# Moving the precomputation of the second FFN's first weight operands from the mixer projections into the first FFN's up projection, merged with the output-projection spill

A Trainium2 kernel in Tile, reviewed for correctness before it was run.

## The reference

~~~python
import math
import jax, jax.numpy as jnp
from jax import lax
import numpy as np
D_MODEL = 1024
BATCH = 1
SEQ = 1024
DEPTH = 2
CHUNK = 64
N_MIXERS = 2
MLA_HEADS = 8
MLA_Q_LORA = 512
MLA_KV_LORA = 256
MLA_NOPE = 128
MLA_ROPE = 64
MLA_V = 128
ROPE_THETA = 10000.0
Q_BLOCK = 128
ML_HEADS = 4
ML_DV = D_MODEL // ML_HEADS
ML_DK = ML_DV // 2
D_FF = 2816
CONV_W = 3
EPS = 1e-6
N_MLA_LAYERS = (DEPTH + N_MIXERS - 1) // N_MIXERS
N_ML_LAYERS = DEPTH // N_MIXERS
kernel_name = "hybrid_mla_mlstm_convffn_adaln"
def rms_norm(x, gain=None):
    x32 = x.astype(jnp.float32)
    y = x32 * lax.rsqrt(jnp.mean(x32 * x32, axis=-1, keepdims=True) + EPS)
    if gain is not None:
        y = y * gain.astype(jnp.float32)
    return y.astype(x.dtype)
def rope_tables(positions):
    inv_freq = 1.0 / (ROPE_THETA ** (jnp.arange(0, MLA_ROPE, 2, dtype=jnp.float32) / MLA_ROPE))
    ang = positions.astype(jnp.float32)[..., None] * inv_freq
    return jnp.cos(ang), jnp.sin(ang)
def apply_rope(t, cos, sin):
    t32 = t.astype(jnp.float32)
    t1, t2 = jnp.split(t32, 2, axis=-1)
    out = jnp.concatenate([t1 * cos - t2 * sin, t1 * sin + t2 * cos], axis=-1)
    return out.astype(t.dtype)
def mla_mixer(h, cos, sin, w_in, q_norm, w_q_up, kv_norm, w_kv_up, w_out):
    B, S, _ = h.shape
    proj = h @ w_in
    cq, ckv, k_rope = jnp.split(proj, [MLA_Q_LORA, MLA_Q_LORA + MLA_KV_LORA], axis=-1)
    q = (rms_norm(cq, q_norm) @ w_q_up).reshape(B, S, MLA_HEADS, MLA_NOPE + MLA_ROPE)
    q_nope = q[..., :MLA_NOPE]
    q_rope = apply_rope(q[..., MLA_NOPE:], cos[:, :, None, :], sin[:, :, None, :])
    k_rope = apply_rope(k_rope, cos, sin)
    kv = (rms_norm(ckv, kv_norm) @ w_kv_up).reshape(B, S, MLA_HEADS, MLA_NOPE + MLA_V)
    k_nope, v = kv[..., :MLA_NOPE], kv[..., MLA_NOPE:]
    scale = (MLA_NOPE + MLA_ROPE) ** -0.5
    n_blk = S // Q_BLOCK
    k_chunk = jnp.arange(S) // CHUNK
    def to_blocks(t):
        return t.reshape(B, n_blk, Q_BLOCK, *t.shape[2:]).swapaxes(0, 1)
    def attend(args):
        qn, qr, blk = args
        s = (jnp.einsum('bqhd,bkhd->bhqk', qn, k_nope)
             + jnp.einsum('bqhr,bkr->bhqk', qr, k_rope)).astype(jnp.float32) * scale
        q_chunk = (blk * Q_BLOCK + jnp.arange(Q_BLOCK)) // CHUNK
        allowed = k_chunk[None, :] <= q_chunk[:, None]
        s = jnp.where(allowed, s, -jnp.inf)
        p = jax.nn.softmax(s, axis=-1).astype(v.dtype)
        return jnp.einsum('bhqk,bkhd->bqhd', p, v)
    o = lax.map(attend, (to_blocks(q_nope), to_blocks(q_rope), jnp.arange(n_blk)))
    o = o.swapaxes(0, 1).reshape(B, S, MLA_HEADS * MLA_V)
    return o @ w_out
def mlstm_mixer(h, w_in, b_gates, head_norm, w_out):
    B, S, _ = h.shape
    NC = S // CHUNK
    H = ML_HEADS
    qk_w, v_w = H * ML_DK, H * ML_DV
    proj = h @ w_in
    q, k, v, o, gates = jnp.split(proj, [qk_w, 2 * qk_w, 2 * qk_w + v_w, 2 * qk_w + 2 * v_w], axis=-1)
    gates = gates.astype(jnp.float32) + b_gates.astype(jnp.float32)
    i_pre, f_pre = gates[..., :H], gates[..., H:]
    log_f = jax.nn.log_sigmoid(f_pre)
    def to_chunks(t, d):
        return t.astype(jnp.float32).reshape(B, NC, CHUNK, H, d).transpose(1, 0, 3, 2, 4)
    def gate_chunks(t):
        return t.reshape(B, NC, CHUNK, H).transpose(1, 0, 3, 2)
    qc = to_chunks(q, ML_DK)
    kc = to_chunks(k, ML_DK) * (ML_DK ** -0.5)
    vc = to_chunks(v, ML_DV)
    ic = gate_chunks(i_pre)
    bc = lax.cumsum(gate_chunks(log_f), axis=3)
    causal = jnp.tril(jnp.ones((CHUNK, CHUNK), dtype=bool))
    def step(carry, inp):
        C, n, m = carry
        qt, kt, vt, it, bt = inp
        dmat = jnp.where(causal, bt[..., :, None] - bt[..., None, :] + it[..., None, :], -jnp.inf)
        inter_log = bt + m[..., None]
        m_t = jnp.maximum(inter_log, jnp.max(dmat, axis=-1))
        inter_w = jnp.exp(inter_log - m_t)
        s_mat = jnp.einsum('bhtd,bhsd->bhts', qt, kt) * jnp.exp(dmat - m_t[..., None])
        num = (inter_w[..., None] * jnp.einsum('bhvd,bhtd->bhtv', C, qt)
               + jnp.einsum('bhts,bhsv->bhtv', s_mat, vt))
        den = inter_w * jnp.einsum('bhd,bhtd->bht', n, qt) + jnp.sum(s_mat, axis=-1)
        h_out = num / jnp.maximum(jnp.abs(den), jnp.exp(-m_t))[..., None]
        b_last = bt[..., -1]
        w_log = b_last[..., None] - bt + it
        m_new = jnp.maximum(b_last + m, jnp.max(w_log, axis=-1))
        decay = jnp.exp(b_last + m - m_new)
        ws = jnp.exp(w_log - m_new[..., None])
        C_new = decay[..., None, None] * C + jnp.einsum('bhs,bhsv,bhsd->bhvd', ws, vt, kt)
        n_new = decay[..., None] * n + jnp.einsum('bhs,bhsd->bhd', ws, kt)
        return (C_new, n_new, m_new), h_out
    init = (jnp.zeros((B, H, ML_DV, ML_DK), jnp.float32),
            jnp.zeros((B, H, ML_DK), jnp.float32),
            jnp.zeros((B, H), jnp.float32))
    _, hc = lax.scan(step, init, (qc, kc, vc, ic, bc))
    hs = hc.transpose(1, 0, 3, 2, 4).reshape(B, S, H, ML_DV)
    hs = hs * lax.rsqrt(jnp.mean(hs * hs, axis=-1, keepdims=True) + EPS)
    hs = hs * head_norm.astype(jnp.float32).reshape(H, ML_DV)
    y = hs.reshape(B, S, v_w) * jax.nn.sigmoid(o.astype(jnp.float32))
    return y.astype(h.dtype) @ w_out
def conv_ffn(h, w_up, conv_w, conv_b, w_down):
    a, g = jnp.split(h @ w_up, 2, axis=-1)
    a = lax.conv_general_dilated(a, conv_w[:, None, :], window_strides=(1,),
                                 padding=[(CONV_W - 1, 0)],
                                 dimension_numbers=('NWC', 'WIO', 'NWC'),
                                 feature_group_count=D_FF) + conv_b
    return (jax.nn.gelu(a, approximate=False) * g) @ w_down
def setup_inputs(seed: int = 0) -> dict:
    key = jax.random.key(seed)
    ks = iter(jax.random.split(key, 32))
    D = D_MODEL
    def nrm(shape, fan_in, mult=1.0):
        return jax.random.normal(next(ks), shape, jnp.float32) * (mult * fan_in ** -0.5)
    def gain(shape):
        return 1.0 + 0.02 * jax.random.normal(next(ks), shape, jnp.float32)
    x = jax.random.normal(next(ks), (BATCH, SEQ, D), jnp.float32)
    c = jax.random.normal(next(ks), (BATCH, D), jnp.float32)
    offset = jax.random.randint(next(ks), (BATCH,), 0, 4096, dtype=jnp.int32)
    positions = offset[:, None] + jnp.arange(SEQ, dtype=jnp.int32)[None, :]
    mod_w = nrm((DEPTH, D, 6 * D), D, 0.5)
    mod_b = 0.02 * jax.random.normal(next(ks), (DEPTH, 6 * D), jnp.float32)
    NA = N_MLA_LAYERS
    mla_w_in = nrm((NA, D, MLA_Q_LORA + MLA_KV_LORA + MLA_ROPE), D)
    mla_q_norm = gain((NA, MLA_Q_LORA))
    mla_w_q_up = nrm((NA, MLA_Q_LORA, MLA_HEADS * (MLA_NOPE + MLA_ROPE)), MLA_Q_LORA)
    mla_kv_norm = gain((NA, MLA_KV_LORA))
    mla_w_kv_up = nrm((NA, MLA_KV_LORA, MLA_HEADS * (MLA_NOPE + MLA_V)), MLA_KV_LORA)
    mla_w_out = nrm((NA, MLA_HEADS * MLA_V, D), MLA_HEADS * MLA_V)
    NB = N_ML_LAYERS
    ml_w_in = nrm((NB, D, 2 * ML_HEADS * ML_DK + 2 * ML_HEADS * ML_DV + 2 * ML_HEADS), D)
    i_bias = 0.1 * jax.random.normal(next(ks), (NB, ML_HEADS), jnp.float32)
    f_bias = (jnp.linspace(3.0, 6.0, ML_HEADS, dtype=jnp.float32)[None, :]
              + 0.1 * jax.random.normal(next(ks), (NB, ML_HEADS), jnp.float32))
    ml_b_gates = jnp.concatenate([i_bias, f_bias], axis=-1)
    ml_head_norm = gain((NB, ML_HEADS * ML_DV))
    ml_w_out = nrm((NB, ML_HEADS * ML_DV, D), ML_HEADS * ML_DV)
    ffn_w_up = nrm((DEPTH, D, 2 * D_FF), D)
    ffn_conv_w = nrm((DEPTH, CONV_W, D_FF), CONV_W)
    ffn_conv_b = 0.02 * jax.random.normal(next(ks), (DEPTH, D_FF), jnp.float32)
    ffn_w_down = nrm((DEPTH, D_FF, D), D_FF)
    final_norm = gain((D,))
    return {"x": x, "c": c, "positions": positions,
            "mod_w": mod_w, "mod_b": mod_b,
            "mla_w_in": mla_w_in, "mla_q_norm": mla_q_norm, "mla_w_q_up": mla_w_q_up,
            "mla_kv_norm": mla_kv_norm, "mla_w_kv_up": mla_w_kv_up, "mla_w_out": mla_w_out,
            "ml_w_in": ml_w_in, "ml_b_gates": ml_b_gates, "ml_head_norm": ml_head_norm,
            "ml_w_out": ml_w_out,
            "ffn_w_up": ffn_w_up, "ffn_conv_w": ffn_conv_w, "ffn_conv_b": ffn_conv_b,
            "ffn_w_down": ffn_w_down, "final_norm": final_norm}
def reference(x, c, positions, mod_w, mod_b,
              mla_w_in, mla_q_norm, mla_w_q_up, mla_kv_norm, mla_w_kv_up, mla_w_out,
              ml_w_in, ml_b_gates, ml_head_norm, ml_w_out,
              ffn_w_up, ffn_conv_w, ffn_conv_b, ffn_w_down, final_norm):
    cos, sin = rope_tables(positions)
    c_act = jax.nn.silu(c)
    for i in range(DEPTH):
        mod = c_act @ mod_w[i] + mod_b[i]
        sh_a, sc_a, g_a, sh_f, sc_f, g_f = [t[:, None, :] for t in jnp.split(mod, 6, axis=-1)]
        h = rms_norm(x) * (1 + sc_a) + sh_a
        j = i // N_MIXERS
        if i % N_MIXERS == 0:
            y = mla_mixer(h, cos, sin, mla_w_in[j], mla_q_norm[j], mla_w_q_up[j],
                          mla_kv_norm[j], mla_w_kv_up[j], mla_w_out[j])
        else:
            y = mlstm_mixer(h, ml_w_in[j], ml_b_gates[j], ml_head_norm[j], ml_w_out[j])
        x = x + g_a * y
        h = rms_norm(x) * (1 + sc_f) + sh_f
        x = x + g_f * conv_ffn(h, ffn_w_up[i], ffn_conv_w[i], ffn_conv_b[i], ffn_w_down[i])
    return rms_norm(x, final_norm)
_drawn_inputs = setup_inputs
def setup_inputs(seed=0):
    import zlib
    import numpy as np
    out = dict(_drawn_inputs(seed))
    spreads = {}
    factors = {'mla_q_norm': 8.0,
     'mla_kv_norm': 8.0,
     'ml_head_norm': 47.937,
     'ffn_conv_b': 21.526,
     'final_norm': 8.943}
    for name, (base, spread) in spreads.items():
        noise = np.random.default_rng([zlib.crc32(name.encode()), seed]).standard_normal(out[name].shape)
        drawn = base * np.exp(spread * noise) if base else spread * noise
        out[name] = __import__('jax').numpy.asarray(drawn.astype(out[name].dtype))
    for name, factor in factors.items():
        out[name] = (out[name] * factor).astype(out[name].dtype)
    return out
~~~

## The kernel before

This version passed the check below.

Parts that the change does not touch are left out, as marked.

~~~python
import math
from contextlib import ExitStack
import numpy as np
import concourse.bass as bass
import concourse.tile as tile
from concourse import mybir
from concourse.masks import make_identity
from concourse._compat import with_exitstack
F32 = mybir.dt.float32
F32R = mybir.dt.float32r
I32 = mybir.dt.int32
AF = mybir.ActivationFunctionType
ALU = mybir.AluOpType
AX = mybir.AxisListType
P = 128
D = 1024
S = 1024
KT = D // P
WIN = 832
HS = 512
NH = 8
MH = 4
NC = 8
FT = 22
EPS = 1e-6
QSCALE = (128 + 64) ** -0.5
KSCALE = 128 ** -0.5
NEG = -3.0e38
AFTER_SSQ = 6
EVAC = (7, 9)
INNER = 5
EARLY = 2
DVA = 258
QK1 = 5
SCALE_ACT = ((0, 0), (1, 0), (1, 1))
STEPS = "nspppnspppoooonmooso", "nnsposppooponpmspoopo"
XW = (4, 2)
WARM = 14
W0, W0_RSTD, WF, WF_RSTD = (6, 10), (4, 8), (4, 5), (4, 4)
SHARE = 7
GATES = (2, 20, 24, 28)
MODS = (0,) * 4 + (2,) * 11 + (3,)
BS = 3
K_SSQ, K_ROWS, K_ROPE, K_NORM = 2, 4, 3, 3
ROWS_A = ((),) * 6 + ((0, 1, 2, 3), (4, 5))
ROWS_B = ((6, 7), (), (8, 9, 10, 11), (12, 13, 14), (), (), (), ())
K_SHIFT = 0
AFTER_RSTD = 3
AHEAD, LOOK, RAWS, MRAWS = 4, (7, 5), 5, 2
X_WAIT, X_RSTD = (12, 3), (8, 3)
TURN = 2
XB = (2, 0)
HB = ((4, 3), (1, 5))
_W = [("mb0", 48), ("mb1", 48), ("qn", 4), ("kvn", 2), ("hn", 8), ("fn", 8), ("invf", 1), ("mg", 3), ("gb", 2),
      ("cw0", 66), ("cb0", 22), ("cw1", 66), ("cb1", 22)]
COL = {}
# ... lines 57 to 60 left out
NCOL = _o
COLS = ((0, COL["cw0"]), (COL["cw0"], COL["cw1"]), (COL["cw1"], NCOL))
INVF = [
# ... lines 64 to 69 left out
U_QN, U_QR, U_KV, U_OUT0 = 0, 4, 6, 10
U_MQ, U_MK, U_MV, U_MO, U_MG, U_OUT1 = 0, 4, 8, 16, 24, 25
U_MV0 = (U_MV, U_MV + 1, U_MG)
PAIRS = tuple((U_MQ + i, U_MK + i) for i in range(4)) + ((U_MO, U_MO + 1),)
OG = 2
TWO_PI = 2.0 * math.pi
# ... lines 76 to 78 left out
MAGIC = 1.5 * 2.0 ** 23
PI_IN = 3.1415925
@with_exitstack
def trunk_kernel(ctx: ExitStack, tc: tile.TileContext, xT, pos, c_d, cols_d, mod_w, win, winT, w0, w1, wf, wd, out):
    nc = tc.nc
    PSUM = bass.MemoryType.PSUM
# ... lines 85 to 89 left out
    cst = ctx.enter_context(tc.tile_pool(name="cst", bufs=1))
    blk = ctx.enter_context(tc.tile_pool(name="blk", bufs=1))
    dram = ctx.enter_context(tc.tile_pool(name="dram", bufs=1, space=bass.MemoryType.DRAM))
    psA = ctx.enter_context(tc.tile_pool(name="psA", bufs=4, space=PSUM))
    def phase(name, **kw):
        st = ExitStack()
        p = st.enter_context(tc.tile_pool(name=name, bufs=1, reuse_waits="tile", **kw))
# ... lines 97 to 105 left out
    def block(i, shape, dt, name):
        return blk.tile(shape, dt, tag=f"b{i}", name=nm(name))
    crow = cst.tile([P, D], F32, name="crow")
    nc.sync.dma_start(crow, c_d.broadcast_to([P, D]))
    act.activation(crow, crow, AF.Silu)
    cols = [cst.tile([P, COLS[0][1]], F32, name="cols"), None, None]
    ident = cst.tile([P, P], F32, name="ident")
    make_identity(nc, ident)
    ones = cst.tile([P, 1], F32, name="ones")
    pool.memset(ones, 1.0)
    nhalf = cst.tile([P, 4], F32, name="nhalf")
    pool.memset(nhalf, -0.5)
    modc = [cst.tile([P, 48], F32, name=f"modc{i}") for i in range(2)]
    def col(name, i=0):
        return cols_at(COL[name] + i)
    def cols_at(o, n=1):
        i = next(i for i, (a, b) in enumerate(COLS) if a <= o < b)
        return cols[i][:, o - COLS[i][0]:o - COLS[i][0] + n]
    def load_cols(i, p):
        a, b = COLS[i]
        if i > 0:
            cols[i] = p.tile([P, b - a], F32, name=f"cols{i}")
        nc.sync.dma_start(cols[i], cols_d[:, a:b])
    def mm_tile(name):
        return psA.tile([P, HS], F32, tag="mm", name=nm(name))
    def unit(src, w=1024):
        raw = wp.tile([P, 1024], F32, tag="wraw", bufs=wraws, name=nm("wraw"))[:, 0:w]
        nc.sync.dma_start(raw, src)
        hi = wp.tile([P, 1024], F32R, tag="whi", bufs=wbufs, name=nm("whi"))[:, 0:w]
        lo = wp.tile([P, 1024], F32R, tag="wlo", bufs=wbufs, name=nm("wlo"))[:, 0:w]
        act.activation(hi, raw, AF.Copy)
        dve.tensor_tensor(lo, raw, hi.bitcast(F32), ALU.subtract)
        return hi, lo
    def mm3(ps, ls, rs, first, last, more=False):
        lh, ll = ls
        rh, rl = rs
        pe.matmul(ps, lh, rh, start=first, stop=False, skip_group_check=more)
        pe.matmul(ps[:, 0:rl.shape[-1]], lh, rl, start=False, stop=False, skip_group_check=more)
        pe.matmul(ps, ll, rh, start=False, stop=last, skip_group_check=more)
        turns()
    def turns():
        for e in list(queue):
            e[0] -= 1
            if e[0] == 0:
# ... lines 150 to 160 left out
    queue = []
    def later(n, fn, key):
        queue.append([n, fn, key])
    def need(key):
        while any(e[2] is key for e in queue):
            e = next(e for e in queue if e[2] is key)
            queue.remove(e)
            e[1]()
# ... lines 169 to 181 left out
    class Squares:
        def __init__(self, p, w=HS, share=False, bufs=2, eng=None, pin=False, sqs=2):
            tile_ = lambda tag, n, size=HS: p.tile([P, size], F32, tag=f"{tag}{size}", bufs=n, name=nm(tag))[:, 0:w]
            self.w, self.n, self.share, self.eng, self.pin = w, 0, share, eng or dve, pin
            self.t = tile_("ssq", bufs, w)
            self.sq = lambda: tile_("sq", sqs, w)
            self.more = []
        def keep(self, x):
            sq = self.sq()
            act.activation(sq, x, AF.Square)
            self.more.append(sq)
        def add(self, x, **kw):
            pin = tc.keep_in_program_order if self.pin else lambda i: i
# ... lines 195 to 202 left out
    def rstd_cols(ssq, n, ps=None):
        st = (ps or mm_tile)("st")
        nt = ssq.w // P
        for t in range(nt):
            terms = [ssq.t, *ssq.more]
            for i, v in enumerate(terms):
                pe.matmul(st[:, t:t + 1], v[:, t * P:(t + 1) * P], ones, start=i == 0, stop=i == len(terms) - 1)
        var = cst.tile([P, 4], F32, tag="var", bufs=2, name=nm("var"))
        rstd = cst.tile([P, 4], F32, tag="rstd", bufs=2, name=nm("rstd"))
# ... lines 212 to 215 left out
    def to_rows(rstd, w, ps=None):
# ... lines 217 to 219 left out
        return rb
    def rstd_later(ssq, n, key, then, wait=None, ps=None, turn=AFTER_RSTD):
        def cols_():
            rstd = rstd_cols(ssq, n, ps)
            later(turn, lambda: then(to_rows(rstd, ssq.w, ps)), key)
        later(wait or AFTER_SSQ, cols_, key)
    def norm_k(p, x, rb, l, j, k, hhi, hlo):
        sh = modc[l][:, j * 8 + k:j * 8 + k + 1]
        sc = modc[l][:, (j + 1) * 8 + k:(j + 1) * 8 + k + 1]
        t = p.tile([P, 1024], F32, tag="raw", bufs=RAWS, name=nm("nt"))[:, 0:HS]
# ... lines 230 to 248 left out
    def tab_tile(i, dt, name):
        return pt.tile([P, S], dt, tag=f"t{i}", name=nm(name))
# ... lines 251 to 253 left out
    psS = stS.enter_context(tc.tile_pool(name="psS", bufs=1, space=PSUM, reuse_waits="tile"))
# ... lines 255 to 258 left out
    us = [[(p0w if k < INNER else p0).tile([P, w], F32R, name=f"win{j}{k}") for j, w in (("h", 896), ("l", 768))]
# ... lines 260 to 262 left out
    def small(name):
        return psS.tile([P, HS], F32, tag="sm", bufs=1, name=nm(name))
# ... lines 265 to 292 left out
    def in_acc():
        return [mm_tile("ia") for _ in range(4)] + [psS.tile([P, HS], F32, tag="ia", bufs=3, name=nm("ia"))
                                                    for _ in range(3)]
    def rope_tables(scr):
        Q = S // 4
# ... lines 298 to 315 left out
        cs_d = dram.tile([3, 4, 32, Q], F32, name="csd")
# ... lines 317 to 325 left out
    def x_rows(hf):
        def keep_rb(rb):
            rbs[hf] = p0.tile([P, HS], F32, tag="rbs", bufs=2, name=nm("rbs"))
# ... lines 329 to 341 left out
    rows, shrow, inb = [], None, cst.tile([P, 7], F32, name="inb")
    def load_row():
        r = len(rows)
        if r < KT + 7:
            i = r % 6
            rows.append(tab_tile(i, F32, "row") if i < 4 else p0.tile([P, D], F32, tag=f"row{i}", name=nm("row")))
# ... lines 348 to 489 left out
    psB = stB.enter_context(tc.tile_pool(name="psB", bufs=1, space=PSUM, reuse_waits="tile"))
    o_d = [[dram.tile([P, HS], F32, name=f"od{hf}_{i}") for i in range(NH)] for hf in range(2)]
# ... lines 492 to 540 left out
    qrs = [pa.tile([P, S], F32R, name=f"qr{i}") for i in range(3)]
    def scores(q, kk, qr, hf):
        p = p_a[:, 0:4 * HS].rearrange("p (i s) -> p i s", i=4) if hf == 0 else block(1, [P, 4, S], F32, "p")
        for i in range(4):
            qs, qrs_ = slice(i * P, (i + 1) * P), slice(hf * HS + i * P, hf * HS + (i + 1) * P)
            L = (hf * 4 + i + 1) * P
            ps = psB.tile([P, 1024], F32, tag="sc", bufs=2, name=nm("sc"))
# ... lines 548 to 551 left out
            for c0, c1 in zip(parts, parts[1:]):
# ... lines 553 to 555 left out
                ops = ((q[0], kk[0]), (q[0], kk[1]), (q[1], kk[0]), (qr, kkh), (qr, kkl))
                for n, (a, b) in enumerate(ops):
                    pe.matmul(ps[:, cs], a[:, qs if n < 3 else qrs_], b[:, cs], start=n == 0, stop=n == 4)
            nmx = pa.tile([P, 1], F32, tag="nmx", bufs=4, name=nm("nmx"))
            sm = pa.tile([P, 1], F32, tag="sm", bufs=4, name=nm("sm"))
# ... lines 561 to 564 left out
            rs = pa.tile([P, 1], F32, tag="rs", bufs=4, name=nm("rs"))
# ... lines 566 to 571 left out
    def attend(p, v, i, hf, head):
        nk = hf * 4 + 4
        def turn(kt):
# ... lines 575 to 578 left out
            ph = pa.tile([P, HS], F32R, tag="ph", bufs=TURN + 1, name=nm("ph"))
            pl = pa.tile([P, HS], F32R, tag="pl", bufs=TURN + 1, name=nm("pl"))
# ... lines 581 to 597 left out
        ot = pa.tile([P, HS], F32, tag="ot", bufs=1, name=nm("ot"))
# ... lines 599 to 640 left out
    def projections():
        for g in range(NH // 2):
# ... lines 643 to 648 left out
            def k_of(i, hf):
                if hf == 0:
                    kks[i] = [pa.tile([P, S], F32R, tag=f"k{j}", bufs=2, name=nm("k")) for j in range(2)]
                proj_k(kks[i], part(kvu, i * 256, 256), hf)
            def q_of(i, hf):
                q = qs[i, hf] = [pa.tile([P, HS], F32R, tag=f"q{j}", bufs=2, name=nm("q")) for j in range(2)]
# ... lines 655 to 719 left out
    def open_ffn(i):
# ... lines 721 to 723 left out
        psC = stP.enter_context(tc.tile_pool(name="psC", bufs=1, space=PSUM, reuse_waits="tile"))
        return stX, px, stP, psC
    def store_x(l, hf, m, x):
        nc.sync.dma_start(x_d[l][hf][m], x[:, m, :])
    def out_proj(px, psC, osrc, us, w, l, early=0):
        def up_ps(name):
            return psC.tile([P, HS], F32, tag="up", bufs=4, name=nm(name))
        stN, pn = phase("pn", side="right")
        xs, T = [], {}
        todo = [w[m] for hf in range(2) for m in range(KT)][early + len(us):]
        for hf in range(2):
            o, x = osrc(hf)
            xs.append(x)
            ssq = Squares(pn)
            for m in range(KT):
                if hf or m >= early:
                    while todo and len(us) < 2:
                        with tc.high_priority():
                            us.append(unit(todo.pop(0)))
                    ps = op_mm(o, us.pop(0))
                    gate_x(x[:, m, :], m, ps, l, 2)
                store_x(2 * l, hf, m, x)
                ssq.keep(x[:, m, :]) if hf and m == KT - 1 else ssq.add(x[:, m, :])
            if hf == 0:
# ... lines 748 to 751 left out
        for n, i in (("T1", 1), ("B22", 6), ("T2", 5), ("T3", 7)):
            t = (px if i > 5 else blk).tile([P, KT, HS], F32R, tag=f"b{i}", name=nm(n))
# ... lines 754 to 809 left out
    def home(px, i, dt, name):
        return (px if i > 5 else blk).tile([P, KT, HS], dt, tag=f"b{i}", name=nm(name))
    def mlp(px, psC, T, l, u_d, pd, done, cols, extra=None, scaled=None, store=None, more=None, spill=None, homes=(6, 0), first=None):
# ... lines 813 to 815 left out
        def raw(m, i):
            t = px.tile([P, 1024], F32, tag="raw", bufs=RAWS, name=nm("raw"))
# ... lines 818 to 820 left out
        def wop(src, eng):
            if not room:
                t = [wp.tile([P, 1024], F32R, tag=f"w{j}", bufs=wbufs, name=nm(f"w{j}")) for j in ("hi", "lo")]
# ... lines 824 to 828 left out
        def weights_of(raw, room_for=None):
# ... lines 830 to 832 left out
            def w_s1(g):
                g["rg"] = raw(g["m"], 1)
                t = room_for() if room_for else wp.tile([P, 1024], F32, tag="wraw", bufs=wraws, name=nm("wsum"))
# ... lines 836 to 857 left out
        def bank(name):
            return psC.tile([P, HS], F32, tag="up", bufs=4, name=nm(name))
        def half_a(g):
            return pf.tile([P, HS + 2], F32, tag="a", bufs=5, name=nm("a"))
        def conv(g, a):
            t = pf.tile([P, HS], F32, tag="ct", bufs=4, name=nm("ct"))
# ... lines 864 to 884 left out
        def p5(g, w):
            g["D"] = bank("pd")
            prod(g["D"], w, "T1", True)
            g["g2"] = pf.tile([P, HS], F32, tag="g2", bufs=2, name=nm("g2"))
# ... lines 889 to 896 left out
        def p6(g, w):
            prod(g["A"], w, "T2", False)
            with tc.high_priority():
                dve.tensor_tensor(g["a2"][:, 2:], g["a2"][:, 2:], g["A"], ALU.add)
            g["t1"] = conv(g, g.pop("a1"))
            g["t2"] = conv(g, g.pop("a2"))
        def p7(g, w):
            prod(g["A"], w, "T3", False)
            with tc.high_priority():
                dve.tensor_tensor(g["g2"], g["g2"], g["A"], ALU.add)
            out(g, 1, g["t2"], g["g2"])
        def p4(g, w):
            prod(g["A"], w, "T4", False)
            with tc.high_priority():
                out(g, 0, g["t1"], g["A"])
        def sequence(groups, made, run):
            seq = [(k, g) for g in groups[:AHEAD] for k in (1, 2)]
            a, b = groups[0:2], groups[2:4]
            for k, pair in ((5, a), (3, a), (6, a), (7, a), ((5, 4), b), (3, b), (6, b), (7, b), (4, b)):
                seq += [(k, g) for g in pair] if k != (5, 4) else [(5, b[0]), (5, b[1]), (4, a[0]), (4, a[1])]
            for n in range(AHEAD, len(groups)):
                prev = (lambda k: [(k, groups[n - 1])]) if n > AHEAD else lambda k: []
                g = groups[n]
                seq += [(5, g), (1, g), *prev(7), (2, g), *prev(4), (3, g), (6, g)]
            seq += [(k, groups[-1]) for k in (7, 4)]
            return [(lambda k=k, g=g: made[k](g), lambda w, k=k, g=g: run[k](g, w)) for k, g in seq]
        seq = sequence([{"m": m, "again": m < AHEAD} for m in range(FT)], weights_of(raw),
                       {1: p1, 2: p2, 3: p3, 4: p4, 5: p5, 6: p6, 7: p7})
        if first is not None:
            seq[:len(FIRST)] = [(lambda i=i: first(i), seq[i][1]) for i in range(len(FIRST))]
        if spill is not None:
            items = list(spilled(weights_of, spill, 2, [(k, m) for m in range(4) for k in (1, 2, 5, 3, 6, 7, 4)]))
            for n in range(4):
                at = SPILL[0] + n * (SPILL[1] + 7)
                seq[at:at] = items[n * 7:n * 7 + 7]
        ends = {k: len(seq) - 1 - i for i, k in enumerate((4, 7, 6, 3, 0, 2, 0, 1, 5))}
        hooks = {}
        def hook(i, fn):
            hooks.setdefault(i, []).append(fn)
        order = [(g, op) for g in range(len(DG)) for op in ORD[g]]
        Q, ops, xs, W = {}, {}, [None, None], {}
        where = {"q11": ("A", 0, 1), "q21": ("A", 1, 1), "q12": ("B", 0, 0), "q22": ("B", 1, 0)}
        def q(g, name):
            k0, n = DG[g]
            t, i, hf = where[name]
            if (g, t) not in Q:
                Q[g, t] = home(px, 2 if t == "A" else homes[0], F32, "q")
            v = Q[g, t][:, 4 * i:4 * i + n]
            if (g, name) not in Q:
                Q[g, name] = v
                for j in range(n):
                    nc.sync.dma_start(v[:, j, :], u_d[k0 + i * n + j][hf])
            return v
        def operand(i):
            g, op = order[i]
            n = DG[g][1]
            t = blk.tile([P, KT, HS], F32R, tag=f"b{SLOT[i % 4]}", name=nm("U"))
            ops[i] = t[:, 0:4], t[:, 4:8]
            src, a, b = {"B11": ("q11", None, None), "B21": ("q21", None, None), "B22": ("q22", None, None),
                         "T1": ("q11", "q12", "q11"), "T2": ("q11", "q22", "q11"), "T3": ("q12", "q22", "q12"),
                         "T4": ("q21", "q21", "q11")}[op]
            src, a, b = [v and q(g, v) for v in (src, a, b)]
            for k0, k1 in ((0, 2), (2, n)):
                w = src[:, k0:k1, :]
                hi, lo = [v[:, k0:k1, :] for v in ops[i]]
                if a is not None:
# ... lines 963 to 969 left out
        def block_of(g, p, b):
            k0, n = DG[g]
            if (g, p, b) not in W:
                t = (pd[0] if b > 1 else px).tile([P, 1024], F32, tag="raw1" if b > 1 else "raw",
# ... lines 974 to 980 left out
        def two_sum(g, p):
            W[g, p, "s"] = wp.tile([P, 1024], F32, tag="wraw", bufs=wraws, name=nm("wsum"))[:, 0:2 * DG[g][1] * P]
# ... lines 983 to 991 left out
        def d_two(g, p, op):
# ... lines 993 to 1003 left out
            hi, lo = [wp.tile([P, 1024], F32R, tag=f"w{j}", bufs=wbufs, name=nm(f"w{j}"))[:, 0:n] for j in ("hi", "lo")]
# ... lines 1005 to 1013 left out
        def d_run(i, p, w, t0=0, width=HS):
# ... lines 1015 to 1027 left out
            gate_x(xs[hf][:, m, cs], m, ps[:, cs], l, 5)
            if g == len(DG) - 1 and op in ("B22", "T3", "B21", "T4"):
                for c0, cw_ in ((0, HS),) if hf == 0 else cols:
                    if t0 <= c0 < t0 + width:
# ... lines 1032 to 1034 left out
                        with tc.high_priority():
                            if op == "T4" and (p == 3 or p == 2 and c0 > 0):
                                stats[hf, c0].keep(xs[hf][:, m, c0:c0 + cw_])
                            else:
                                stats[hf, c0].add(xs[hf][:, m, c0:c0 + cw_])
                        if store is not None:
                            store(hf, m, xs[hf])
                        if scaled is not None:
                            scaled(xs[hf][:, m, c0:c0 + cw_], m)
            if g == len(DG) - 1 and p == 3 and op in ("T3", "T4"):
                done(hf, t0, width, xs[hf], stats[hf, t0])
        def load_x_tiles(hf):
# ... lines 1047 to 1053 left out
        for i in REST:
            hook(i, lambda: (need(T["T1"]), piece(T["rest"])))
        hook(ends[5], lambda: whole_operand(0))
        hook(ends[2], lambda: whole_operand(1))
        hook(ends[3], lambda: (q(0, "q12"), q(0, "q22")))
        hook(ends[7], lambda: load_x_tiles(1))
        hook(ends[4] + 2, turn)
        hook(ends[4] + 2, lambda: load_x_tiles(0))
        for i, (g, op) in enumerate(order):
            parts = cols if i == len(order) - 1 else ((0, HS),)
            gen = []
            for t0, width in parts:
                for p in range(4):
                    if i == 0 and p in (0, 2):
                        hook(len(seq) - 1, lambda p=p: whole_operand(2 + p // 2))
                    if p == 0 and t0 == 0 and 0 < i and i + 3 < len(order):
                        hook(len(seq) - 1, lambda i=i, gen=gen: gen.append(operand(i + 3)))
                    if p in (0, 2) and t0 == 0 and 0 < i and i + 3 < len(order):
                        hook(len(seq) - 1, lambda gen=gen, p=p: piece(gen[0], 1 + p))
                    make = lambda g=g, p=p, op=op: d_w(g, p, op)
                    seq.append((make, lambda w, i=i, p=p, t0=t0, width=width: d_run(i, p, w, t0, width)))
        e = ends[4]
        seq[e:e + 3] = [*seq[e + 1:e + 3], seq[e]]
        base = len(seq)
        if more is not None:
            seq += more(weights_of, prod, bank, sequence, lambda i, fn: hook(base + i, fn))
        ws = []
        for i, (_, run_) in enumerate(seq):
            while len(ws) < len(seq) and len(ws) <= i + LOOK[(i - base if i >= base else i) >= 2 * AHEAD]:
                ws.append(seq[len(ws)][0]())
            run_(ws[i])
            for fn in hooks.get(i, ()):
                fn()
            if extra is not None and i < ends[4] + 1:
                extra(i)
    SLOT = (1, 4, 3, 5)
    DG = ((0, 4), (8, 4), (16, 3))
    REST = (7, 8, 10)
    DOTS = 28
    SPILL = (47, 21)
    FIRST = [(k, m) for m in range(4) for k in (1, 2)] + [(k, m) for k in (5, 3, 6, 7) for m in range(2)]
    FIRST_AT = 23
    def spilled(weights_of, spill, home, items):
        rooms, groups = [], {}
        def room_for():
            if not rooms:
                t = block(home, [P, 4, 1024], F32, "sp")
                rooms.extend([t[:, i, :] for i in range(4)])
            rooms.append(rooms.pop(0))
            return rooms[-1]
        made = weights_of(lambda m, i: spill[0](room_for(), m, i), room_for)
        for k, m in items:
            g = groups.setdefault(m, {"m": m, "again": False})
            yield (lambda k=k, g=g: made[k](g)), (lambda w, k=k, m=m: spill[1](k, m, w))
    ff_d = [[dram.tile([P, 1024], F32, name=f"ff{i}{j}") for j in "hl"] for i in range(len(FIRST) // 2)]
    ff_w = {}
    def ff_load(t, m, i):
        nc.sync.dma_start(t, wf[1, m, i])
        return t
    def ff_store(k, m, hl):
        i = FIRST.index((k, m))
        for d, v in zip(ff_d[i // 2], hl):
            nc.sync.dma_start(d[:, i % 2 * HS:(i % 2 + 1) * HS], v.bitcast(F32))
    def ff_first(i):
        if i % 2 == 0:
            w = [wp.tile([P, 1024], F32R, tag=f"w{j}", bufs=wbufs, name=nm(f"w{j}")) for j in ("hi", "lo")]
            for v, d in zip(w, ff_d[i // 2]):
                nc.gpsimd.dma_start(v, d.bitcast(F32R))
            for j in range(2):
                ff_w[i + j] = [v[:, j * HS:(j + 1) * HS] for v in w]
        return ff_w[i]
    pF = []
    ORD = (("B11", "B21", "T1", "B22", "T2", "T3", "T4"),) * 2 + (("B11", "T1", "T2", "B22", "T3", "B21", "T4"),)
    x_d = [[[dram.tile([P, HS], F32, name=f"xd{i}_{hf}_{m}") for m in range(KT)] for hf in range(2)] for i in range(3)]
    u_d = [[[dram.tile([P, HS], F32, name=f"ud{l}_{m}_{hf}") for hf in range(2)] for m in range(FT)] for l in range(2)]
    SEVEN = {1: "B11", 2: "B21", 5: "T1", 6: "T2", 3: "B22", 7: "T3", 4: "T4"}
    wo_d = [{(op, p): [dram.tile([P, 1024], F32, name=f"wo{l}{op}{p}{j}") for j in "hl"]
             for op in SEVEN.values() for p in (0, 2)} for l in range(2)]
    def spill_units(l, w, u0):
        def load(t, m, i):
            nc.sync.dma_start(t, w[u0 + m + 4 * i])
            return t
        def store(k, m, hl):
            for d, v in zip(wo_d[l][SEVEN[k], m // 2 * 2], hl):
                nc.sync.dma_start(d[:, m % 2 * HS:(m % 2 + 1) * HS], v.bitcast(F32))
        return load, store
    class OutProj:
        ORDER = "B11", "T1", "T2", "B22", "T3", "B21", "T4"
        HOME = {"B11": 3, "T1": 4, "T2": 1, "B22": 7, "T3": 3, "B21": 7, "T4": 1}
        def __init__(self, l, o):
            self.l, self.o, self.ops, self.w = l, o, {}, {}
            self.a, self.d = {}, {}
        def load(self, op, p):
            w = [wp.tile([P, 1024], F32R, tag=f"w{j}", bufs=wbufs, name=nm(f"w{j}")) for j in ("hi", "lo")]
            for v, d in zip(w, wo_d[self.l][op, p]):
# ... lines 1149 to 1151 left out
        def ahead(self, op, p, n=2):
            todo = [(o, q) for o in self.ORDER for q in (0, 2)]
            i = todo.index((op, p // 2 * 2)) + n
            if p % 2 == 0 and i < len(todo):
                self.load(*todo[i])
        def operand(self, px, op):
            q = {"q12": self.o[0][:, 0:4], "q22": self.o[0][:, 4:8], "q11": self.o[1][:, 0:4], "q21": self.o[1][:, 4:8]}
# ... lines 1159 to 1183 left out
    O_WAIT, O_RSTD = (6, 3), (4, 3)
    def out_seven(job, px, psC, xs, l):
        def up_ps(name):
            return psC.tile([P, HS], F32, tag="up", bufs=4, name=nm(name))
# ... lines 1188 to 1191 left out
        for op in job.ORDER[1:]:
            if op != "T1":
                job.operand(px, op)
            for p in range(4):
                job.ahead(op, p)
                done = job.add(xs, op, p, job.product(op, p, up_ps))
                if done:
                    hf, m = done
                    ssq[hf] = ssq[hf] or Squares(pn)
                    store_x(2 * l, hf, m, xs[hf])
                    (ssq[hf].keep if hf and m == KT - 1 else ssq[hf].add)(xs[hf][:, m, :])
                if (op, p) == ("T3", 3):
# ... lines 1204 to 1218 left out
    mods = mod_steps(((0, 5), (1, 1), (1, 0)), lambda: pF[0].tile([P, D], F32, tag="mraw", bufs=1, name=nm("mraw")))
    hT, hx = {}, [None, None]
    b12_d = [dram.tile([P, HS], F32, name=f"b12d{k}") for k in range(4)]
    qk_d = [[[dram.tile([P, HS], F32, name=f"qkd{hd}_{i}_{hf}") for hf in range(2)] for i in range(2)]
            for hd in range(MH)]
    og_d = [[dram.tile([P, HS], F32, name=f"ogd{m}_{hf}") for hf in range(2)] for m in range(OG)]
    va_d = dram.tile([P, 1024], F32, name="vad")
    gtok = cst.tile([P, 2 * MH, NC], F32, name="gtok")
    def up_bank(name):
        return psC.tile([P, HS], F32, tag="up", bufs=4, name=nm(name))
    def done(hf, t0, w, x, ssq):
# ... lines 1230 to 1235 left out
        else:
            for n, i in (("T1", 1), ("B22", 2), ("T2", 6), ("T3", 5)):
                t = (px if i > 5 else blk).tile([P, KT, HS], F32R, tag=f"b{i}", name=nm(n))
# ... lines 1239 to 1244 left out
    def mixer_products(weights_of, prod, bank, sequence, hook):
        def unit_raw(m, i):
            t = px.tile([P, 1024], F32, tag="raw", bufs=RAWS, name=nm("raw"))
            nc.sync.dma_start(t, w1[PAIRS[m][i]])
            return t
        def held(tag, shape, bufs):
            return pD[0].tile(shape, F32, tag=tag, bufs=bufs, name=nm("c"))[:, 0:HS]
# ... lines 1252 to 1295 left out
            t = held("raw1", [P, 1024], 4)
            with tc.high_priority():
                act.activation(t, g["A"], AF.Copy, scale=scale_of(g))
            result(g, 1, 0, t)
        def b12():
            t = block(1, [P, KT, HS], F32R, "B12")
            hT["B12"] = t[:, 0:4], t[:, 4:8]
            for k in (0, 2):
                r = px.tile([P, 1024], F32, tag="raw", bufs=RAWS, name=nm("raw")).rearrange("p (k t) -> p k t", k=2)
                for i in range(2):
                    nc.sync.dma_start(r[:, i, :], b12_d[k + i])
                split_two(hT["B12"], k, r)
        vps = []
        def v_first(j, w):
            if j == 0:
                need(hT["B11"])
                vps.extend(mm_tile("vf") for _ in range(4))
            for k in range(3 * j, min(3 * j + 3, KT)):
                for t in range(4):
                    mm3(vps[t][:, 0:264], [x[:, k, t * P:(t + 1) * P] for x in hT["h"]], wk(w, k % 3, 264),
                        k == 0, k == KT - 1)
            if j == 2:
                v = pD[0].tile([P, 1024], F32, tag="raw1", bufs=4, name=nm("v"))
                with tc.high_priority():
                    for t in range(4):
                        act.activation(v[:, t * 256:(t + 1) * 256], vps[t][:, 0:256], AF.Copy)
                        dve.tensor_copy(gtok[:, :, t], vps[t][:, 256:264])
                nc.sync.dma_start(va_d, v)
        n = len(PAIRS)
        for i in REST:
            hook(i + 3, lambda: (need(hT["T1"]), piece(hT["rest"])))
        hook(n * 7 - 2 + len(FIRST), b12)
        seq = [(lambda j=j: unit(w1[U_MV0[j]]), lambda w, j=j: v_first(j, w)) for j in range(3)]
        seq += sequence([{"m": m, "again": m < AHEAD} for m in range(n)], weights_of(unit_raw),
                        {1: p1, 2: p2, 3: p3, 4: p4, 5: p5, 6: p6, 7: p7})
        items = sorted(FIRST, key=lambda x: (x[1], (1, 2, 5, 3, 6, 7).index(x[0])))
        for i, item in enumerate(spilled(weights_of, (ff_load, ff_store), 0, items)):
            seq.insert(FIRST_AT + 2 * i, item)
        return seq
    pD = []
    mlp(px, psC, T, 0, u_d[0], pD, done, ((0, HS),), lambda i: piece(mods, i >= DOTS and i % 4 == 0),
        store=lambda hf, m, x: store_x(1, hf, m, x), more=mixer_products, spill=spill_units(1, w1, U_OUT1))
    for _ in mods:
        pass
    def hk(hf, k, sl=slice(None)):
        if hf == 0:
            return [x[:, k, sl] for x in hT["h"]]
        return [x[:, k % 4, sl] for x in hT["B22" if k > 3 else "B12"]]
    uv = [unit(w1[i]) for i in U_MV0]
    stP.close()
    pD[1].close()
    stX.close()
    stM, pm = phase("pm", side="right")
    stQ = ExitStack()
    psD = stQ.enter_context(tc.tile_pool(name="psD", bufs=4, space=PSUM, reuse_waits="tile"))
    ys = [block(i, [P, KT, HS], F32, "y") for i in (5, 0)]
    def qk_load(hd):
        r = []
        for i, t in enumerate(("qT", "kT")):
            r.append([pm.tile([P, HS], F32, tag=f"{t}{hf}", name=nm(t)) for hf in range(2)])
            for hf in range(2):
                nc.sync.dma_start(r[i][hf], qk_d[hd][i][hf])
        return r
    def og_load():
        for m in range(OG):
            for hf in range(2):
                nc.sync.dma_start(ys[hf][:, m, :], og_d[m][hf])
    R = MH * NC
    def px(name):
        return psD.tile([P, HS], F32, tag="mx", name=nm(name))
    def gt(name, w=P):
        return pm.tile([R, w], F32, name=name)
    def va_tiles():
        hi, lo = [pm.tile([P, 8, w], F32R, tag=f"va{w}", name=nm("va")) for w in (DVA, 256)]
        pool.memset(hi[:, :, 256:DVA].bitcast(F32), 1.0)
        return hi, lo
    def v_proj(hd):
        va = va_tiles()
        uv = [unit(w1[U_MV + 2 * hd + i]) for i in range(2)]
        yield va
        for t2 in range(4):
# ... lines 1377 to 1386 left out
    def ogates():
        u = unit(w1[U_MO + OG])
        yield
        for m in range(OG, KT):
            if m > OG:
                u = unit(w1[U_MO + m])
            for hf in range(2):
                ps = mm_tile("inp")
# ... lines 1395 to 1400 left out
    def pair(tag):
        return [pm.tile([P, HS], F32R, tag=f"{tag}{j}", bufs=2, name=nm(tag)) for j in "hl"]
# ... lines 1403 to 1408 left out
    def load_rows(hd, hf):
        o = (hd * NC + hf * 4) * P
        e, ib = crow[:, hf * HS:(hf + 1) * HS], pm.tile([P, HS], F32, tag="ib", name=nm("ib"))
        for i, t in enumerate((e, ib)):
            nc.sync.dma_start(t, g_d[i][:, o:o + HS].broadcast_to([P, HS]))
        grows.append((e, ib))
# ... lines 1415 to 1443 left out
    def chain(hd, pre, va, res):
# ... lines 1445 to 1449 left out
        def state(cc):
            pc = px("pc")[:, 0:DVA]
            mm3(pc, part(cc, 2), vs(cc), True, True)
            Cn = pm.tile([P, DVA], F32, tag="C", bufs=2, name=nm("C"))
            hi, lo = [pm.tile([P, DVA], F32R, tag=f"C{j}", bufs=3, name=nm("C")) for j in "hl"]
# ... lines 1455 to 1464 left out
        for hf in range(2):
            ob = pm.tile([P, 4, DVA], F32, tag="ob", bufs=2, name=nm("ob"))
            ss = pm.tile([P, 4], F32, tag="ss", bufs=2, name=nm("ss"))
# ... lines 1468 to 1480 left out
            d = pm.tile([P, 4], F32, tag="d", bufs=2, name=nm("d"))
            dve.scalar_tensor_tensor(d, den, -1.0, gcol[:, o:o + 4], ALU.mult, ALU.max)
            dve.tensor_tensor(d, d, den, ALU.max)
            r = pm.tile([P, 4], F32, tag="r", bufs=2, name=nm("r"))
# ... lines 1485 to 1488 left out
            s = pm.tile([P, 4], F32, tag="s", bufs=2, name=nm("s"))
# ... lines 1490 to 1509 left out
    crow2 = pm.tile([P, D], F32, name="crow2")
    nc.sync.dma_start(crow2, c_d.broadcast_to([P, D]))
    act.activation(crow2, crow2, AF.Silu)
    mods = mod_steps(((1, 2), (1, 4), (1, 3)),
                     lambda: pm.tile([P, D], F32, tag="mraw", bufs=MRAWS, name=nm("mraw")), crow2)
# ... lines 1515 to 1517 left out
    v0 = wp.tile([P, 1024], F32, tag="wraw", bufs=wraws, name=nm("v0"))
# ... lines 1519 to 1531 left out
    grow = pm.tile([1, 2 * R], F32, name="grow")
    mend = pm.tile([1, R], F32, name="mend")
    mprow = pm.tile([1, R], F32, name="mprow")
# ... lines 1535 to 1538 left out
    gcol = pm.tile([P, 4 * R], F32, name="gcol")
    g_d = [dram.tile([1, R * P], F32, name=f"gd{i}") for i in range(2)]
    def gates0():
        ps = px("gg")
        for i, g in enumerate((gi, gf)):
            gs = gtok[:, i * MH:(i + 1) * MH, :].rearrange("p h c -> p (h c)")
            pe.transpose(ps[0:R, i * P:(i + 1) * P], gs, ident)
# ... lines 1546 to 1586 left out
    def gates3():
        ps = px("gcol")
        for i, g in enumerate((ga, gws, gem)):
            pe.transpose(ps[:, i * R:(i + 1) * R], g, ident[0:R, 0:R])
        pe.transpose(ps[:, 3 * R:4 * R], dec.to_broadcast([R, P]), ident[0:R, 0:R])
# ... lines 1592 to 1601 left out
    GA, GWS, GEM, GDEC = range(4)
# ... lines 1603 to 1629 left out
    for op in ("B11", "T1"):
        job.operand(None, op)
    job.load("B11", 0)
    job.load("B11", 2)
    for p in range(4):
        job.ahead("B11", p)
# ... lines 1636 to 1648 left out
    T = out_seven(job, px, psC, xs, 1)
    mods = mod_steps(((1, 5),), lambda: pF[0].tile([P, D], F32, tag="mraw", bufs=1, name=nm("mraw")))
# ... lines 1651 to 1659 left out
    def done(hf, t0, w, x, ssq):
        rstd_later(ssq, D, xs, lambda rb: final(x, hf, t0, w, rb), WF[hf],
                   lambda name: psC.tile([P, HS], F32, tag="up", bufs=4, name=nm(name)), WF_RSTD[hf])
# ... lines 1663 to 1674 left out
def arrange(inputs):
    a = {k: np.asarray(v) for k, v in inputs.items()}
    f = np.float32
    xT = np.ascontiguousarray(a["x"][0].T).reshape(KT, P, S)
# ... lines 1679 to 1692 left out
    put("invf", np.tile(invf, 4)[:, None])
    put("mg", np.tile(np.array([[MAGIC, -MAGIC, math.pi / 2]], f), (P, 1)))
# ... lines 1695 to 1711 left out
    wm = a["ml_w_in"][0]
    w1 = np.empty((33, P, 1024), f)
    w1[U_MQ:U_MQ + 8] = _units(wm[:, 0:1024])
    wg = np.concatenate([wm[:, 1024:1280], wm[:, 3072:]], axis=1).reshape(KT, P, 264).transpose(1, 0, 2)
    for i, u in enumerate(U_MV0):
        part = wg[:, 3 * i:3 * i + 3].reshape(P, -1)
        w1[u, :, :part.shape[1]] = part
        w1[u, :, part.shape[1]:] = 0
    for i in range(1, MH):
        wv = wm[:, 1024 + i * 256:1024 + (i + 1) * 256].reshape(2, 4, P, 256)
        w1[U_MV + 2 * i:U_MV + 2 * i + 2] = wv.transpose(0, 2, 1, 3).reshape(2, P, 1024)
    w1[U_MO:U_MO + 8] = _units(wm[:, 2048:3072])
    w1[U_OUT1:U_OUT1 + 8] = _units(a["ml_w_out"][0])
    wf = np.empty((2, FT, 2, P, 1024), f)
    wd = np.empty((2, KT, P, FT * P), f)
# ... lines 1727 to 1731 left out
    return [("xT", xT), ("pos", pos), ("c", a["c"]), ("cols", cols), ("mod_w", mod_w), ("win", win),
            ("winT", winT), ("w0", w0), ("w1", w1),
            ("wf", wf), ("wd", wd)]
def kernel(**inputs):
# ... lines 1736 to 1739 left out
    for name, a in arrange(inputs):
        arrays[f"in_{name}"] = a
        args.append(nc.dram_tensor(f"in_{name}", a.shape, mybir.dt.from_np(a.dtype), kind="ExternalInput").ap())
    args.append(nc.dram_tensor("out_0", (KT, P, S), F32, kind="ExternalOutput").ap())
# ... lines 1744 to 1748 left out
~~~

## The change

The second FFN's first sixteen weight operands are split into high and low parts ahead of time and kept in DRAM, so that its start is not limited by weight preparation. That work moves out of the mixer's projection sequence into the first FFN's up projection, where it joins the mixer output projection's 28 spilled operands in one list. The list is spread in evenly spaced batches that share the scratch in block 2. The mixer sequence becomes shorter, and its `b12` hook moves with it.

~~~diff
--- before.py
+++ after.py
@@ -924,12 +924,13 @@
                        {1: p1, 2: p2, 3: p3, 4: p4, 5: p5, 6: p6, 7: p7})
         if first is not None:
             seq[:len(FIRST)] = [(lambda i=i: first(i), seq[i][1]) for i in range(len(FIRST))]
         if spill is not None:
-            items = list(spilled(weights_of, spill, 2, [(k, m) for m in range(4) for k in (1, 2, 5, 3, 6, 7, 4)]))
-            for n in range(4):
-                at = SPILL[0] + n * (SPILL[1] + 7)
-                seq[at:at] = items[n * 7:n * 7 + 7]
+            items = list(spilled(weights_of, spill[:2], 2, spill[2]))
+            for n in range(SPILL[2]):
+                m = len(items) // SPILL[2]
+                at = SPILL[0] + n * (SPILL[1] + m)
+                seq[at:at] = items[n * m:n * m + m]
         ends = {k: len(seq) - 1 - i for i, k in enumerate((4, 7, 6, 3, 0, 2, 0, 1, 5))}
         hooks = {}
         def hook(i, fn):
             hooks.setdefault(i, []).append(fn)
@@ -1089,11 +1090,10 @@
     SLOT = (1, 4, 3, 5)
     DG = ((0, 4), (8, 4), (16, 3))
     REST = (7, 8, 10)
     DOTS = 28
-    SPILL = (47, 21)
+    SPILL = (40, 21, 5)
     FIRST = [(k, m) for m in range(4) for k in (1, 2)] + [(k, m) for k in (5, 3, 6, 7) for m in range(2)]
-    FIRST_AT = 23
     def spilled(weights_of, spill, home, items):
         rooms, groups = [], {}
         def room_for():
             if not rooms:
@@ -1113,8 +1113,14 @@
     def ff_store(k, m, hl):
         i = FIRST.index((k, m))
         for d, v in zip(ff_d[i // 2], hl):
             nc.sync.dma_start(d[:, i % 2 * HS:(i % 2 + 1) * HS], v.bitcast(F32))
+    def up_spill():
+        load, store = spill_units(1, w1, U_OUT1)
+        ff = sorted(FIRST, key=lambda x: (x[1], (1, 2, 5, 3, 6, 7).index(x[0])))
+        items = [(k, m) for m in range(4) for k in (1, 2, 5, 3, 6, 7, 4)] + [(k, m + 4) for k, m in ff]
+        return (lambda t, m, i: load(t, m, i) if m < 4 else ff_load(t, m - 4, i),
+                lambda k, m, w: store(k, m, w) if m < 4 else ff_store(k, m - 4, w), items)
     def ff_first(i):
         if i % 2 == 0:
             w = [wp.tile([P, 1024], F32R, tag=f"w{j}", bufs=wbufs, name=nm(f"w{j}")) for j in ("hi", "lo")]
             for v, d in zip(w, ff_d[i // 2]):
@@ -1323,19 +1329,16 @@
                 nc.sync.dma_start(va_d, v)
         n = len(PAIRS)
         for i in REST:
             hook(i + 3, lambda: (need(hT["T1"]), piece(hT["rest"])))
-        hook(n * 7 - 2 + len(FIRST), b12)
+        hook(n * 7 - 2, b12)
         seq = [(lambda j=j: unit(w1[U_MV0[j]]), lambda w, j=j: v_first(j, w)) for j in range(3)]
         seq += sequence([{"m": m, "again": m < AHEAD} for m in range(n)], weights_of(unit_raw),
                         {1: p1, 2: p2, 3: p3, 4: p4, 5: p5, 6: p6, 7: p7})
-        items = sorted(FIRST, key=lambda x: (x[1], (1, 2, 5, 3, 6, 7).index(x[0])))
-        for i, item in enumerate(spilled(weights_of, (ff_load, ff_store), 0, items)):
-            seq.insert(FIRST_AT + 2 * i, item)
         return seq
     pD = []
     mlp(px, psC, T, 0, u_d[0], pD, done, ((0, HS),), lambda i: piece(mods, i >= DOTS and i % 4 == 0),
-        store=lambda hf, m, x: store_x(1, hf, m, x), more=mixer_products, spill=spill_units(1, w1, U_OUT1))
+        store=lambda hf, m, x: store_x(1, hf, m, x), more=mixer_products, spill=up_spill())
     for _ in mods:
         pass
     def hk(hf, k, sl=slice(None)):
         if hf == 0:
~~~

## The check

The check is the build for the chip, then a run in the instruction-level simulator with its race detector on. The run must end, and the outputs must be finite and agree with the reference within bounds. The ways it can end:

A. it passes
B. a data race: two accesses to the same memory (SBUF, PSUM or DRAM) that nothing orders, a PSUM bank conflict among them
C. a semaphore race: a wait that different increments can meet, or an increment or clear that is not ordered with a wait and can change what the wait sees
D. deadlock or hang: instructions wait on each other for ever, whether the build finds the cycle, the simulator stops, or the run times out
E. NaN or inf turns up in an output or on the way
F. wrong values: finite, but they differ from the reference by more than the check allows
G. a read of memory that was never written or still holds another tile's data, or an access out of bounds
H. the build refuses the kernel: no space, an operand or instruction that the hardware rules do not allow, or a check of the builder such as low-precision accumulation
I. the chip stops the program with an error

## The review, before the run

**Least trusted place: how the merged list is divided into batches.**

`up_spill` builds `[(k, m) for m in range(4) for k in (1, 2, 5, 3, 6, 7, 4)]`, which is 28 items. It then appends `ff`, the sorted `FIRST`. `FIRST` has 4·2 + 4·2 = 16 entries, so the list holds 44.

With `SPILL = (40, 21, 5)`, the loop takes `m = len(items) // SPILL[2]` = 44 // 5 = 8. It inserts `items[n * m:n * m + m]` for n = 0..4, which covers items 0..39. No line inserts items 40..43. The old code had 4 batches of 7 for 28 items, and a separate loop inserted all sixteen `FIRST` items, so neither had a remainder.

The missing four can be named. The sort is by (m, order of k). Group 0 gives six items (28..33) and group 1 gives six (34..39). Group 2 gives (1,2),(2,2) and group 3 gives (1,3),(2,3), which are items 40..43. Their `made[k](g)` and `ff_store` never run.

In `FIRST` these four have indices 4, 5, 6 and 7. `ff_store` writes `ff_d[i // 2]`, so both halves of the hi and lo tiles of `ff_d[2]` and `ff_d[3]` have no writer. `ff_store` is their only writer in the code shown, and the old insertion loop in `mixer_products` is deleted.

The readers remain. `seq[:len(FIRST)] = [(lambda i=i: first(i), seq[i][1]) ...]` calls `ff_first(4)` and `ff_first(6)`. Each runs `nc.gpsimd.dma_start(v, d.bitcast(F32R))` over a full [128, 1024] tile. These DRAM tiles were never written. The data are the stationary operands of products 1 and 2 for groups 2 and 3, so NaN would reach PSUM if the read were allowed. The first fault is the unwritten read itself, unless the tool notices only the NaN.

**Checked and found safe**

- Positions: the up sequence has 22·7 = 154 entries. Batches start at 40, 69, 98, 127 and 156. The last ends before 164 of 194, well ahead of the end hooks at 185 and later.
- Block 2: `sp` is [P, 4, 1024] F32, 16 KiB per partition, the same as a [P, KT, HS] block. The next use shown in this phase, the `q` tiles of type "A", begins at `ends[5]` = 185, after the last spill run. The home is unchanged from the passing version; only the start moves from 47 to 40.
- Rooms: raw and sum tiles come from `room_for()`. Reuse of the four slices follows program order and is ordinary tile dependency tracking.
- Group keys: FFN groups become 4..7, apart from the output groups 0..3. Both lambdas subtract 4 before `wf[1, m, i]` and `FIRST.index`, so the inserted items load and store the right data.
- Output projection: all 28 of its items lie in the first 40, so `wo_d[1]` is complete.
- `spill[:2]` gives `spilled` the pair it unpacks. `up_spill` is called after `spill_units` is defined.
- Shared slots: the spill draws only hi/lo weight tiles from the common tags, and each spilled operand is last read by its DMA store. Batches of 8 instead of 7 do not hold more at once, because the look-ahead is unchanged.
- `b12`: the mixer sequence shrinks from 54 to 38, and the hook moves from 49 to 33. T1 occupies block 1, and its last product (k = 5 of the last group) is at index 29, before the block is taken again.
- Block 0 loses the old spill tile. No PSUM bank or explicit semaphore is touched.

**Chances**

A 2, B 2, C 1, D 7, E 21, F 3, G 56, H 7, I 1.

The main doubt is whether the missing writes are reported as the unwritten read, as NaN, or as a build refusal.

Forecast: G

## The result

The version produced NaN or inf.

~~~text
NonfiniteError: ff2h_4263 has 131072 nan elements, 100%
~~~

## The repair

A later version passed the same check. Against the failing version:

~~~diff
--- before.py
+++ after.py
@@ -1085,19 +1085,19 @@
             run_(ws[i])
             for fn in hooks.get(i, ()):
                 fn()
             if extra is not None and i < ends[4] + 1:
                 extra(i)
     SLOT = (1, 4, 3, 5)
     DG = ((0, 4), (8, 4), (16, 3))
     REST = (7, 8, 10)
     DOTS = 28
-    SPILL = (40, 21, 5)
+    SPILL = (40, 10, 11)
     FIRST = [(k, m) for m in range(4) for k in (1, 2)] + [(k, m) for k in (5, 3, 6, 7) for m in range(2)]
     def spilled(weights_of, spill, home, items):
         rooms, groups = [], {}
         def room_for():
             if not rooms:
                 t = block(home, [P, 4, 1024], F32, "sp")
                 rooms.extend([t[:, i, :] for i in range(4)])
             rooms.append(rooms.pop(0))
             return rooms[-1]
~~~

## Why

**The fault.** The merged spill list is cut into equal batches with an integer division, and the remainder is dropped. `up_spill` builds 28 output-projection items and appends the sixteen entries of `FIRST`, so `items` holds 44. `SPILL = (40, 21, 5)` asks for five batches. Then `m = len(items) // SPILL[2]` is 44 // 5 = 8, and `seq[at:at] = items[n * m:n * m + m]` inserts items 0 to 39. Nothing inserts items 40 to 43.

**Which items are lost.** `ff` is sorted by group and then by product. Groups 0 and 1 have six entries each, at positions 28 to 39. The last four are (1,2), (2,2), (1,3) and (2,3). In `FIRST` these have indices 4, 5, 6 and 7. `ff_store` puts index i into `ff_d[i // 2]`, so the hi and lo tiles of `ff_d[2]` and `ff_d[3]` get no write in either half. The old insertion loop in `mixer_products`, which placed all sixteen, is deleted.

**How the message arises.** `ff_first` loads a pair of operands at every even index with `nc.gpsimd.dma_start(v, d.bitcast(F32R))`. Indices 0 and 2 read the written tiles `ff_d[0]` and `ff_d[1]`. Index 4 is the first to read an unwritten pair, and `zip(w, ff_d[i // 2])` takes the "h" tile first.

The tiles are named `f"ff{i}{j}"`, so that tile is `ff2h`, the name in the message up to its numeric suffix. Its shape is [128, 1024], which is 131072 elements, and the message says all of them are NaN. A tile with only one half missing would not give 100%. The simulator let the read through to its non-finite check instead of refusing it, so the case is E.

**The repair.** The one changed line is `SPILL = (40, 10, 11)`. Now 44 // 11 = 4, and eleven batches of four cover all 44 items. The last batch is exactly items 40 to 43, the four that were lost, so every `ff_d` tile is written in both halves. This cures the fault; it does not merely silence the check.

The 10 matters as well. The stride becomes 10 + 4 = 14, and the last batch is inserted at 40 + 10·14 = 180, occupying 180 to 183. The final sequence has 154 + 44 = 198 entries and `ends[5]` is 189, so the batches still finish before the end hooks. With eleven batches and the old gap of 21 the stride would be 25. From n = 6 the position 190 would lie beyond the 178 entries then present, and the remaining batches would pile up at the tail (not run). The start 40 is unchanged.

The rest of the change, namely the merged list, the group offset of 4, `spill[:2]` and the moved `b12` hook, is the same in the passing version.

**Not settled.** The message does not name the instruction that was stopped. The numeric suffix is not explained by the code shown. The call that passes `first` to the second FFN is left out, though the message fits `ff_first` being its reader. The division still drops a remainder silently whenever the list length is not a multiple of the batch count.

## On a chip

By the code the harm would be real: the second FFN's products 1 and 2 for groups 2 and 3 would take whatever bytes lie in `ff_d[2]` and `ff_d[3]` as weight operands, and nothing would write them first. The output would be wrong or non-finite unless those bytes happened to be the right operands. What those bytes would hold on a chip, and whether any error would be raised, nothing shown tells.

## The review in hindsight

The cause was found exactly: the review computed 44 // 5 = 8, named items 40 to 43, and traced them to `ff_d[2]` and `ff_d[3]` with the reader `ff_first`. The letter was wrong: G was forecast and the result is E.

The step that went astray is "The first fault is the unwritten read itself, unless the tool notices only the NaN." It assumed that a read of a never-written DRAM tile is refused. The `ff_d` tiles are separate, named tiles of the `dram` pool and have no earlier owner shown. The simulator fills never-written memory with NaN, and here the read of a never-written DRAM tile as float went through to the non-finite check. The fill pointed to NaN in `ff2h`, the first unwritten "h" tile loaded, before any run.

Two safe-line remarks are also loose. "only the start moves from 47 to 40" overlooks that the last spill batch moves too, from 131–137 to 156–163. The review had the new end right elsewhere, and it did no harm. The `b12` line puts the last group's k = 5 product at index 29; by the code it is at 31, after three `v_first` entries and the 28 of the first four groups. That is still ahead of the hook at 33.

## What to carry to other kernels

When work items are dealt out in batches of `len(items) // n`, multiply back and check that batches times batch size equals the list length, because a remainder vanishes without an error. When a producer loop is moved or merged, list every buffer its consumers read and find the write for each index, the last ones above all. Changing the batch count can also change the stride, so recompute the last insertion position against the sequence length and the hooks. In this simulator a scratch DRAM tile with no writer showed up as a fully NaN tile under its own name, and here the count of 131072 with 100% fitted a tile that was missed whole.
